# Half-width bf16 staging buffers with an on-chip refill, static transpose addresses, and regrouped PSUM and semaphore hand-offs in a batched A·Bᵀ kernel

A Trainium2 kernel in Tile, reviewed for correctness before it was run.

## The reference

~~~python
import numpy as np
def setup_inputs():
    batch, m, k, n = 16, 512, 512, 512
    return {
        "a": np.random.randn(batch, m, k).astype(np.float32),
        "b": np.random.randn(batch, n, k).astype(np.float32),
    }
def reference(a: np.ndarray, b: np.ndarray) -> np.ndarray:
    return np.matmul(a, b.transpose(0, 2, 1)).astype(np.float32)
import numpy as _np_drawn
_drawn = setup_inputs
def setup_inputs():
    _np_drawn.random.seed(41569602)
    return _drawn()
~~~

## The kernel before

This version passed the check below.

~~~python
from contextlib import ExitStack
import concourse.bass as bass
import concourse.tile as tile
from concourse import bass_utils, mybir
from concourse._compat import with_exitstack
from concourse.masks import make_identity
@with_exitstack
def kernel_body(
    ctx: ExitStack,
    tc: tile.TileContext,
    a: bass.AP,
    b: bass.AP,
    out: bass.AP,
):
    nc = tc.nc
    P = 128
    batch, M, K = a.shape
    _, N, _ = b.shape
    J = M // P
    KO = K // P
    HP = P // 2
    pairs = batch // 2
    f32 = mybir.dt.float32
    bf16 = mybir.dt.bfloat16
    NL = 7
    NO = 7
    ORDER = "LLLLLLLSLLLLSLSSLSLSLLSSSSSSSSS"
    def sbuf(name, shape, dtype):
        return ctx.enter_context(nc.sbuf_tensor(name, shape, dtype))
    def sem(name):
        return tc.alloc_semaphore(name)
    with tc.tile_critical(no_gpsimd_drain=True):
        ident = sbuf("ident", [P, P], bf16)
        ld = [sbuf(f"ld{i}", [P, 2 * J, K], f32) for i in range(NL)]
        ha = sbuf("ha", [P, 2 * J, K], bf16)
        hb = sbuf("hb", [P, 2 * J, K], bf16)
        ta = sbuf("ta", [P, KO, 2 * J * P], bf16)
        tb = sbuf("tb", [P, KO, 2 * J * P], bf16)
        ob = [sbuf(f"ob{i}", [P, J, N], f32) for i in range(NO)]
        tp = ctx.enter_context(nc.psum_tensor("tp", [P, 4, 2 * J, P], bf16))
        ps = ctx.enter_context(nc.psum_tensor("ps", [P, 4, N], f32))
        s_set = sem("s_set")
        s_ld = [sem(f"s_ld{i}") for i in range(NL)]
        s_second = [sem(f"s_second{i}") for i in range(2)]
        s_st = [sem(f"s_st{i}") for i in range(NO)]
        s_half = sem("s_half")
        s_ca = sem("s_ca")
        s_cb = sem("s_cb")
        s_ta = sem("s_ta")
        s_tb = sem("s_tb")
        s_ea = sem("s_ea")
        s_eb = sem("s_eb")
        s_mm = sem("s_mm")
        s_pv = sem("s_pv")
        s_out = sem("s_out")
        nc.gpsimd.memset(ident[:], 0.0).then_inc(s_set, 1)
        nc.gpsimd.wait_ge(s_set, 1)
        nc.gpsimd.affine_select(
            out=ident[:], in_=ident[:], compare_op=mybir.AluOpType.not_equal, fill=1.0,
            base=0, pattern=[[-1, P]], channel_multiplier=1,
        ).then_inc(s_set, 1)
        n_ld, n_st = 0, 1
        for what in ORDER:
            if what == "L":
                u, slot = n_ld // 2, n_ld % NL
                src = (a if n_ld % 2 == 0 else b)[2 * u:2 * u + 2].rearrange(
                    "e (p j) k -> (e p) j k", j=2 * J
                )
                if n_ld >= NL:
                    v = (n_ld - NL) // 2
                    if (n_ld - NL) % 2 == 0:
                        nc.sync.wait_ge(s_half, 2 * v + 2)
                    else:
                        nc.sync.wait_ge(s_tb, KO * v + 1)
                if n_ld < 2:
                    nc.sync.dma_start(
                        ld[slot][:, :J, :], src[:, :J, :]
                    ).then_inc(s_ld[slot], 16)
                    nc.sync.dma_start(
                        ld[slot][:, J:, :], src[:, J:, :]
                    ).then_inc(s_second[slot], 16)
                else:
                    nc.sync.dma_start(ld[slot][:], src).then_inc(s_ld[slot], 16)
                n_ld += 1
            else:
                slot = n_st % NO
                nc.sync.wait_ge(s_out, n_st + 1)
                nc.sync.dma_start(
                    out[n_st].rearrange("(p j) n -> p j n", j=J), ob[slot][:]
                ).then_inc(s_st[slot], 16)
                n_st += 1
        for n in range(batch - NO, batch - 1):
            nc.sync.wait_ge(s_st[n % NO], 16 * (n // NO + 1))
        nc.vector.nop().then_inc(s_eb, 2)
        nc.vector.wait_ge(s_set, 2)
        for u in range(pairs):
            for x, (h, s_c) in enumerate(((ha, s_ca), (hb, s_cb))):
                n = 2 * u + x
                nc.vector.wait_ge(s_ld[n % NL], 16 * (n // NL + 1))
                nc.vector.tensor_copy(
                    out=h[:, :J, :], in_=ld[n % NL][:, :J, :]
                ).then_inc(s_half, 1)
                if n < 2:
                    nc.vector.wait_ge(s_second[n], 16)
                nc.vector.tensor_copy(
                    out=h[:, J:, :], in_=ld[n % NL][:, J:, :]
                ).then_inc(s_c, 1)
            for ko in range(KO):
                nc.vector.wait_ge(s_tb, KO * u + ko + 1)
                nc.vector.tensor_copy(
                    out=tb[:, ko, :],
                    in_=tp[:, (2 * ko + 1) % 4].rearrange("k j p -> k (j p)"),
                ).then_inc(s_eb, 1)
        nc.scalar.nop().then_inc(s_ea, 2)
        for u in range(pairs):
            for ko in range(KO):
                nc.scalar.wait_ge(s_ta, KO * u + ko + 1)
                for e in range(2):
                    c = nc.scalar.copy(
                        out=ta[:, ko, e * J * P:(e + 1) * J * P].rearrange(
                            "k (j p h) -> k j p h", j=J, h=2
                        ),
                        in_=tp[:, (2 * ko) % 4, :, e * HP:(e + 1) * HP].rearrange(
                            "k (h j) p -> k j p h", h=2
                        ),
                    )
                c.then_inc(s_ea, 1)
            for e in range(2):
                i = 2 * u + e
                if i >= NO:
                    nc.scalar.wait_ge(s_st[i % NO], 16 * (i // NO))
                for j in range(J):
                    nc.scalar.wait_ge(s_mm, J * i + j + 1)
                    c = nc.scalar.copy(
                        out=ob[i % NO][:, j, :].rearrange("m (p j) -> m p j", j=2 * J),
                        in_=ps[:, j, :].rearrange("m (j p) -> m p j", j=2 * J),
                    )
                    if j == J - 1:
                        c.then_inc(s_out, 1)
                    elif e == 0 or j == 0:
                        c.then_inc(s_pv, 1)
                    if i == 1 and j == 0:
                        nc.scalar.wait_ge(s_out, 1)
                        nc.scalar.dma_start(
                            out[0].rearrange("(p j) n -> p j n", j=J), ob[0][:]
                        ).then_inc(s_st[0], 16)
        def take(s, n):
            nc.tensor.wait_ge(s, n).then_inc(s, -n)
        pe = nc.tensor.engine
        with nc.Fori(0, pairs, engines=[pe]):
            take(s_ca, 1)
            take(s_cb, 1)
            with nc.Fori(0, KO // 2, engines=[pe]) as i:
                for ko in range(2):
                    for x, (h, s_t, s_e) in enumerate(((ha, s_ta, s_ea), (hb, s_tb, s_eb))):
                        take(s_e, 1)
                        for j in range(2 * J):
                            t = nc.tensor.transpose(
                                tp[:, 2 * ko + x, j, :],
                                h[:, j, bass.ds(i * (2 * P) + ko * P, P)],
                                ident[:],
                            )
                        t.then_inc(s_t, 1)
            nc.tensor.wait_ge(s_ea, 2)
            nc.tensor.wait_ge(s_eb, 2)
            for e in range(2):
                for j in range(J):
                    if e == 1:
                        take(s_pv, 1)
                    for ko in range(KO):
                        t = nc.tensor.matmul(
                            ps[:, j, :],
                            ta[:, ko, (e * J + j) * P:(e * J + j + 1) * P],
                            tb[:, ko, :].rearrange("k (j p) -> k j p", j=2 * J)[
                                :, :, e * HP:(e + 1) * HP
                            ],
                            start=(ko == 0),
                            stop=(ko == KO - 1),
                        )
                    t.then_inc(s_mm, 1)
    with tc.tile_critical(no_gpsimd_drain=True):
        nc.sync.wait_ge(s_st[(batch - 1) % NO], 16 * ((batch - 1) // NO + 1))
_INS = ['a', 'b']
_OUTS = [((16, 512, 512), 'float32')]
def kernel(**inputs):
    import numpy as _np
    import concourse.bacc as _bacc
    import concourse.tile as _tile
    from concourse import mybir as _mybir
    from concourse.bass_utils import run_bass_kernel_spmd as _run
    nc = _bacc.Bacc("TRN2", target_bir_lowering=False, num_devices=1)
    arrays, args = {}, []
    for name in _INS:
        a = _np.ascontiguousarray(inputs[name])
        if a.dtype.kind in "iu":
            a = a.astype(_np.int64)
        arrays[f"in_{name}_dram"] = a
        args.append(nc.dram_tensor(f"in_{name}_dram", a.shape, _mybir.dt.from_np(a.dtype), kind="ExternalInput").ap())
    for i, (shape, dtype) in enumerate(_OUTS):
        dt = _mybir.dt.from_np(_np.dtype(dtype))
        args.append(nc.dram_tensor(f"out_{i}_dram", shape, dt, kind="ExternalOutput").ap())
    with _tile.TileContext(nc) as tc:
        kernel_body(tc, *args)
    r = _run(nc, [arrays], core_ids=[0])
    got = tuple(r.results[0][f"out_{i}_dram"] for i in range(len(_OUTS)))
    return got[0]
~~~

## The change

The change splits each bf16 operand buffer into two K-halves, `ha`/`wa` and `hb`/`wb`, so that the PE transposes always read the same static addresses. Both passes of the inner PE loop read `h`. Between them VectorE refills `h` from `w` once the first two K-blocks have been transposed. Load slots are released by a single counter, `s_cd`, A and B each get an adjacent pair of transpose banks, and the PE takes its output-bank credits two at a time.

~~~diff
--- before.py
+++ after.py
@@ -18,8 +18,9 @@
     _, N, _ = b.shape
     J = M // P
     KO = K // P
     HP = P // 2
+    HK = K // 2
     pairs = batch // 2
     f32 = mybir.dt.float32
     bf16 = mybir.dt.bfloat16
     NL = 7
@@ -31,10 +32,11 @@
         return tc.alloc_semaphore(name)
     with tc.tile_critical(no_gpsimd_drain=True):
         ident = sbuf("ident", [P, P], bf16)
         ld = [sbuf(f"ld{i}", [P, 2 * J, K], f32) for i in range(NL)]
-        ha = sbuf("ha", [P, 2 * J, K], bf16)
-        hb = sbuf("hb", [P, 2 * J, K], bf16)
+        ha, wa, hb, wb = (
+            sbuf(name, [P, 2 * J, HK], bf16) for name in ("ha", "wa", "hb", "wb")
+        )
         ta = sbuf("ta", [P, KO, 2 * J * P], bf16)
         tb = sbuf("tb", [P, KO, 2 * J * P], bf16)
         ob = [sbuf(f"ob{i}", [P, J, N], f32) for i in range(NO)]
         tp = ctx.enter_context(nc.psum_tensor("tp", [P, 4, 2 * J, P], bf16))
@@ -42,9 +44,9 @@
         s_set = sem("s_set")
         s_ld = [sem(f"s_ld{i}") for i in range(NL)]
         s_second = [sem(f"s_second{i}") for i in range(2)]
         s_st = [sem(f"s_st{i}") for i in range(NO)]
-        s_half = sem("s_half")
+        s_cd = sem("s_cd")
         s_ca = sem("s_ca")
         s_cb = sem("s_cb")
         s_ta = sem("s_ta")
         s_tb = sem("s_tb")
@@ -66,13 +68,9 @@
                 src = (a if n_ld % 2 == 0 else b)[2 * u:2 * u + 2].rearrange(
                     "e (p j) k -> (e p) j k", j=2 * J
                 )
                 if n_ld >= NL:
-                    v = (n_ld - NL) // 2
-                    if (n_ld - NL) % 2 == 0:
-                        nc.sync.wait_ge(s_half, 2 * v + 2)
-                    else:
-                        nc.sync.wait_ge(s_tb, KO * v + 1)
+                    nc.sync.wait_ge(s_cd, n_ld - NL + 1)
                 if n_ld < 2:
                     nc.sync.dma_start(
                         ld[slot][:, :J, :], src[:, :J, :]
                     ).then_inc(s_ld[slot], 16)
@@ -92,25 +90,37 @@
         for n in range(batch - NO, batch - 1):
             nc.sync.wait_ge(s_st[n % NO], 16 * (n // NO + 1))
         nc.vector.nop().then_inc(s_eb, 2)
         nc.vector.wait_ge(s_set, 2)
+        both = ((ha, wa, s_ca, s_ta), (hb, wb, s_cb, s_tb))
         for u in range(pairs):
-            for x, (h, s_c) in enumerate(((ha, s_ca), (hb, s_cb))):
+            for x, (h, w, s_c, s_t) in enumerate(both):
                 n = 2 * u + x
+                src = ld[n % NL]
                 nc.vector.wait_ge(s_ld[n % NL], 16 * (n // NL + 1))
-                nc.vector.tensor_copy(
-                    out=h[:, :J, :], in_=ld[n % NL][:, :J, :]
-                ).then_inc(s_half, 1)
-                if n < 2:
+                nc.vector.wait_ge(s_t, KO * u)
+                if n >= 2:
+                    nc.vector.tensor_copy(out=h[:], in_=src[:, :, :HK]).then_inc(s_c, 1)
+                    nc.vector.tensor_copy(out=w[:], in_=src[:, :, HK:]).then_inc(s_cd, 1)
+                else:
+                    nc.vector.tensor_copy(out=h[:, :J, :], in_=src[:, :J, :HK])
+                    nc.vector.tensor_copy(out=w[:, :J, :], in_=src[:, :J, HK:])
                     nc.vector.wait_ge(s_second[n], 16)
-                nc.vector.tensor_copy(
-                    out=h[:, J:, :], in_=ld[n % NL][:, J:, :]
-                ).then_inc(s_c, 1)
+                    nc.vector.tensor_copy(
+                        out=h[:, J:, :], in_=src[:, J:, :HK]
+                    ).then_inc(s_c, 1)
+                    nc.vector.tensor_copy(
+                        out=w[:, J:, :], in_=src[:, J:, HK:]
+                    ).then_inc(s_cd, 1)
             for ko in range(KO):
+                if ko < 2:
+                    h, w, s_c, s_t = both[ko]
+                    nc.vector.wait_ge(s_t, KO * u + 2)
+                    nc.vector.tensor_copy(out=h[:], in_=w[:]).then_inc(s_c, 1)
                 nc.vector.wait_ge(s_tb, KO * u + ko + 1)
                 nc.vector.tensor_copy(
                     out=tb[:, ko, :],
-                    in_=tp[:, (2 * ko + 1) % 4].rearrange("k j p -> k (j p)"),
+                    in_=tp[:, 2 + ko % 2].rearrange("k j p -> k (j p)"),
                 ).then_inc(s_eb, 1)
         nc.scalar.nop().then_inc(s_ea, 2)
         for u in range(pairs):
             for ko in range(KO):
@@ -119,9 +129,9 @@
                     c = nc.scalar.copy(
                         out=ta[:, ko, e * J * P:(e + 1) * J * P].rearrange(
                             "k (j p h) -> k j p h", j=J, h=2
                         ),
-                        in_=tp[:, (2 * ko) % 4, :, e * HP:(e + 1) * HP].rearrange(
+                        in_=tp[:, ko % 2, :, e * HP:(e + 1) * HP].rearrange(
                             "k (h j) p -> k j p h", h=2
                         ),
                     )
                 c.then_inc(s_ea, 1)
@@ -147,27 +157,26 @@
         def take(s, n):
             nc.tensor.wait_ge(s, n).then_inc(s, -n)
         pe = nc.tensor.engine
         with nc.Fori(0, pairs, engines=[pe]):
-            take(s_ca, 1)
-            take(s_cb, 1)
-            with nc.Fori(0, KO // 2, engines=[pe]) as i:
-                for ko in range(2):
-                    for x, (h, s_t, s_e) in enumerate(((ha, s_ta, s_ea), (hb, s_tb, s_eb))):
+            with nc.Fori(0, 2, engines=[pe]):
+                for x, (h, s_c, s_t, s_e) in enumerate(
+                    ((ha, s_ca, s_ta, s_ea), (hb, s_cb, s_tb, s_eb))
+                ):
+                    take(s_c, 1)
+                    for g in range(2):
                         take(s_e, 1)
                         for j in range(2 * J):
                             t = nc.tensor.transpose(
-                                tp[:, 2 * ko + x, j, :],
-                                h[:, j, bass.ds(i * (2 * P) + ko * P, P)],
-                                ident[:],
+                                tp[:, 2 * x + g, j, :], h[:, j, g * P:(g + 1) * P], ident[:]
                             )
                         t.then_inc(s_t, 1)
             nc.tensor.wait_ge(s_ea, 2)
             nc.tensor.wait_ge(s_eb, 2)
             for e in range(2):
                 for j in range(J):
-                    if e == 1:
-                        take(s_pv, 1)
+                    if e == 1 and j % 2 == 0:
+                        take(s_pv, 2)
                     for ko in range(KO):
                         t = nc.tensor.matmul(
                             ps[:, j, :],
                             ta[:, ko, (e * J + j) * P:(e * J + j + 1) * P],
~~~

## The check

The check is the build for the chip, then a run in the instruction-level simulator with its race detector on. The run must end, and the outputs must be finite and agree with the reference within bounds. The ways it can end:

A. it passes
B. a data race: two accesses to the same memory (SBUF, PSUM or DRAM) that nothing orders, a PSUM bank conflict among them
C. a semaphore race: a wait that different increments can meet, or an increment or clear that is not ordered with a wait and can change what the wait sees
D. deadlock or hang: instructions wait on each other for ever, whether the build finds the cycle, the simulator stops, or the run times out
E. NaN or inf turns up in an output or on the way
F. wrong values: finite, but they differ from the reference by more than the check allows
G. a read of memory that was never written or still holds another tile's data, or an access out of bounds
H. the build refuses the kernel: no space, an operand or instruction that the hardware rules do not allow, or a check of the builder such as low-precision accumulation
I. the chip stops the program with an error

## The review, before the run

**Space and shapes.** Four `[P, 8, 256]` bf16 tensors take 4 KiB each per partition, the same 16 KiB as before. `tp` and `ps` still fill the eight PSUM banks. `src[:, :, :HK]` and `src[:, :, HK:]` match `h` and `w`. Pass 0 yields K-blocks 0 and 1, and pass 1 yields 2 and 3, for both operands. The numerics are unchanged.

**Transpose banks.** The PE writes `tp[:, 2 * x + g]`, ScalarE reads `ko % 2`, and VectorE reads `2 + ko % 2`. Each side starts with two credits. The third `take(s_e, 1)` needs the eviction of block 0, which frees the bank about to be rewritten. After four takes and four evictions the credit is 2 again, so `wait_ge(s_ea, 2)` and `wait_ge(s_eb, 2)` cover all of `ta` and `tb`. Safe.

**`s_ca`, `s_cb`.** There are two increments and two takes per pair. The refill increment follows `wait_ge(s_t, KO * u + 2)`, and the next pair's follows `wait_ge(s_t, KO * u)`. The count never exceeds one. The same waits stop `h` from being overwritten while the PE reads it.

**`s_pv`.** ScalarE posts four per pair: e=0 at j=0,1,2 and e=1 at j=0. `take(s_pv, 2)` at j=0 covers banks 0 and 1. At j=2 it needs the third and fourth posts. The fourth comes after the eviction of e=0, j=3, so banks 2 and 3 are free. Of the PE's work it needs only the e=1, j=0 matmul, which has already been issued, so no cycle arises there. The next pair's e=0 is held by `s_ea`.

**Load slots.** `wait_ge(s_cd, n_ld - NL + 1)` follows the last VectorE read of that slot. An increment on a later VectorE instruction also covered an earlier one in the old `s_half` scheme. For n < 2, the last of four copies posts `s_cd`, after `s_second`.

**Deadlock.** ORDER holds 16 loads and 15 stores. Load 15 waits for `s_cd >= 9`, the conversion of load 8, issued much earlier. ScalarE at i=7 waits for store 0, which it issued itself, and at i=14 for store 7. VectorE waits for `s_ta >= 4u+2` before evicting `tb[:, 0]`. The PE reaches that count without any B eviction. No cycle found.

**`w`, the least trusted place.** VectorE writes `wa` with `tensor_copy(out=w[:], in_=src[:, :, HK:]).then_inc(s_cd, 1)` and later reads it with `tensor_copy(out=h[:], in_=w[:])`. This is a read-after-write on one engine, a kind of dependency the old VectorE stream never had.

The wait before the read is `s_ta >= 4u+2`. The PE posts it after taking `s_ca`, which the `h` copy posted one instruction before the `wa` copy. That chain therefore says nothing about the `wa` write. `wb` has the same gap: `s_tb >= 4u+2` goes back to the `hb` copy, ahead of the `wb` copy. Only SyncE waits on `s_cd`, so VectorE never waits for its own write.

The Trainium skill's VectorE page says the drain between instructions does not make a same-engine read-after-write safe without a semaphore, though one intervening VectorE instruction removed the measured stale read. Here at least two instructions intervene, so silicon would probably return the right bytes. A detector that orders accesses only through semaphores would still see write and read as unordered. The kernel's GpSimd memset and affine_select carry an explicit self-wait, `nc.gpsimd.wait_ge(s_set, 1)`, which points to such a rule. A wait of `s_cd >= 2u+1` before the `wa` refill and `2u+2` before the `wb` refill would close it.

The reverse hazard, rewriting `w` for the next pair, is ordered through `s_c`, the PE and `s_t`.

Chances: A 0.37, B 0.53, C 0.03, D 0.02, E 0.01, F 0.01, G 0.01, H 0.02, I 0.00.

Forecast: B

## The result

The version failed with a data race.

~~~text
RaceCondition: Single-core race (core 0)
READ(wa) without proper synchronization with prior op WRITE(wa) which is DVE instruction #4, but this READ is only synchronized with DVE instructions through #3.
Prior Instruction I-133 : DVE TensorCopy out=[dt.bfloat16@wa_set+1024:[[2048, 128], [1, 1024]]] in=[dt.float32@ld0_set+2304:[[4096, 128], [512, 4], [1, 256]]]  update:S[s_cd]++1
Current Instruction I-142 : DVE TensorCopy wait:S[s_ta]>=2 out=[dt.bfloat16@ha_set:[[2048, 128], [1, 2048]]] in=[dt.bfloat16@wa_set:[[2048, 128], [1, 2048]]]  update:S[s_ca]++1
~~~

## The repair

A later version passed the same check. Against the failing version:

~~~diff
--- before.py
+++ after.py
@@ -114,6 +114,7 @@
             for ko in range(KO):
                 if ko < 2:
                     h, w, s_c, s_t = both[ko]
+                    nc.vector.wait_ge(s_cd, 2 * u + ko + 1)
                     nc.vector.wait_ge(s_t, KO * u + 2)
                     nc.vector.tensor_copy(out=h[:], in_=w[:]).then_inc(s_c, 1)
                 nc.vector.wait_ge(s_tb, KO * u + ko + 1)
~~~

## Why

**The fault.** The change adds an SBUF buffer that VectorE both writes and reads. In the n < 2 branch the last write of `wa` is `tensor_copy(out=w[:, J:, :], in_=src[:, J:, HK:]).then_inc(s_cd, 1)`. The refill `tensor_copy(out=h[:], in_=w[:]).then_inc(s_c, 1)` then reads all of `wa`. Both run on VectorE, and program order on VectorE alone does not count as synchronisation for the detector. For it, an explicit drain must stand between them, or a semaphore chain must lead to the read from the write or from a later VectorE copy.

**Matching the message to the code.** The prior instruction writes `wa_set+1024` from `ld0_set+2304`. A row of `ld0` holds 8 × 512 = 4096 elements, and J·K + HK = 4·512 + 256 = 2304. A row of `wa` holds 8 × 256 = 2048, and its second half starts at 4·256 = 1024. So it is the fourth conversion copy of n = 0. The current instruction waits for `S[s_ta]>=2`, which is `KO * u + 2` at u = 0. It is therefore the `ha` refill at ko = 0 of the first pair.

**Why the read is covered only through #3.** The four copies of n = 0 run in this order:

1. `h[:, :J, :]`, no increment.
2. `w[:, :J, :]`, no increment.
3. `h[:, J:, :]`, increments `s_ca`.
4. `w[:, J:, :]`, increments `s_cd`.

The PE executes `take(s_c, 1)` on `s_ca`, transposes two K-blocks and brings `s_ta` to 2. The refill waits for that. The chain goes back to the third copy and proves copies 1 to 3 complete, so the left half of `wa` is covered. The fourth copy posts only `s_cd`, and only SyncE waited on `s_cd`. VectorE's other waits between that copy and the refill, on `s_ld[1]`, `s_tb` at `KO * u` = 0 and `s_second[1]`, say nothing about that copy.

By the code the gap repeats. For n ≥ 2 the `h` copy posts `s_c` just before the single `w` copy. For `wb`, `s_tb >= 4u + 2` leads back to the `hb` copy, which precedes the last `wb` copy. The `ha` refill posts `s_ca` after that `wb` copy, but the PE takes that credit only in its second pass, after `s_tb` has reached 4u + 2. The run stopped at the first report, so these other places are read from the code.

**The repair.** One line was added: `nc.vector.wait_ge(s_cd, 2 * u + ko + 1)`. Each n raises `s_cd` once, on its last `w` copy, and nothing lowers it. The buffer read at `ko` was written for n = 2u + ko, whose increment is number 2u + ko + 1. At u = 0, ko = 0 the wait is for 1, which is exactly the increment on the reported write. At ko = 1 it is for 2, which covers `wb`.

This is a cure. The increment sits on the writing instruction, so the wait holds the refill until that write completes. It cannot deadlock on itself, because the increments stand earlier in VectorE's own stream. The kept wait on `s_t` does a different job: it stops the refill from overwriting `h` while the PE still reads it. The repair has no unrelated lines, and the later version passed the same check.

**Not settled.** No run shows wrong bytes coming from this read. Whether a wait at ko = 0 alone would leave a report on `wb` was not run; by the code it would.

## On a chip

Probably no harm, though this was not run on a chip. The Trainium skill's VectorE page says that the drain does not make a same-engine read-after-write safe, but that one intervening VectorE instruction removed the stale reads it measured; by the code at least two stand between each last `w` write and its refill. That measurement is an observation and no guarantee, so the wait belongs in the kernel.

## The review in hindsight

The review forecast B and named the buffer, the instruction pair and the missing edge. The deciding step was to trace the refill's wait back to its source: "The PE posts it after taking `s_ca`, which the `h` copy posted one instruction before the `wa` copy." It then checked who waits on `s_cd` and found only SyncE. Its proposed waits, `2u+1` and `2u+2`, are the ones the repair adds.

One small imprecision is that it argued from the n ≥ 2 line, `tensor_copy(out=w[:], in_=src[:, :, HK:])`. The report came from the split n < 2 branch. There the left half of `wa` is already covered by the third copy's `s_ca` increment, and only the right half is exposed. The conclusion is unchanged.

The 0.37 left on A rested on whether the detector accepts program order on one engine. The kernel's existing self-wait `nc.gpsimd.wait_ge(s_set, 1)` pointed to the answer, and the review cited it.

## What to carry to other kernels

When a change makes an engine read a buffer that the same engine wrote, look for a semaphore wait that reaches that exact write; program order alone was reported as a race here. Trace each wait back through the other engines to the instruction that posted the first increment, since that increment says nothing about what the posting engine issues later. Earlier VectorE instructions counted as covered here. An increment posted one instruction too early leaves the last write uncovered; here a wait for the count reached by the increment on that write closed the gap.
